# A change to a kernel

A Trainium2 kernel in raw Bass. Each change is traced through the code before it is run; then its result is given, and at the end why.

## The inputs

From the reference program:

~~~python
D_MODEL = 2048
BATCH = 1
SEQ = 256
DEPTH = 1
HEAD_DIM = 128
SB_HEADS = D_MODEL // (2 * HEAD_DIM)
RET_HEADS = D_MODEL // (2 * HEAD_DIM)
SB_WIDTH = SB_HEADS * HEAD_DIM
RET_WIDTH = RET_HEADS * HEAD_DIM
MIX_WIDTH = SB_WIDTH + RET_WIDTH
IN_WIDTH = 4 * SB_WIDTH + 4 * RET_WIDTH
Q_BLOCK = 128
RET_CHUNK = 128
ROPE_BASE = 10000.0
EPS = 1e-6
DEPTH_2 = 2
N_MEM = 256
SC_WIDTH = 1024
SC_KERNEL = 3
SSD_HEADS = 32
SSD_HEAD_DIM = 64
SSD_WIDTH = SSD_HEADS * SSD_HEAD_DIM
SSD_STATE = 128
SSD_GROUPS = 4
SSD_CONV = 4
SSD_CHUNK = 128
SSD_CONV_DIM = SSD_WIDTH + 2 * SSD_GROUPS * SSD_STATE
DT_MIN = 0.001
DT_MAX = 0.1
MLA_HEADS = 16
MLA_Q_RANK = 768
MLA_KV_RANK = 512
MLA_NOPE = 128
MLA_ROPE = 64
MLA_V = 128
MLA_WIDTH = MLA_HEADS * MLA_V
ROPE_THETA = 10000.0
MEM_HEADS = 4
MEM_HEAD_DIM = 128
MEM_WIDTH = MEM_HEADS * MEM_HEAD_DIM
EVEN_SPLITS = (SC_WIDTH, SC_WIDTH, SC_WIDTH, SC_WIDTH,
               SSD_WIDTH, SSD_CONV_DIM, SSD_HEADS, MEM_WIDTH, MEM_WIDTH)
def setup_inputs(seed=0):
    out = dict(first_inputs(seed))
    for name, value in second_inputs(seed + 1).items():
        if name != "x":
            out[name + "_2"] = value
    return out
def setup_inputs(seed=0):
    import zlib
    import numpy as np
    out = dict(_drawn_inputs(seed))
    spreads = {}
    factors = {'norm_gain': 3.391,
     'sb_q_gain': 8.0,
     'sb_k_gain': 8.0,
     'ret_norm_gain': 7.405,
     'mem_norm_w_2': 8.0,
     'ssd_conv_b_2': 7.192,
     'mem_k0_2': 4.096,
     'mem_v0_2': 3.28,
     'norm1_w_2': 6.436,
     'mla_q_norm_w_2': 8.0,
     'mla_kv_norm_w_2': 8.0,
     'mem_k1_2': 3.47,
     'mem_v1_2': 2.791}
    for name, (base, spread) in spreads.items():
        noise = np.random.default_rng([zlib.crc32(name.encode()), seed]).standard_normal(out[name].shape)
        drawn = base * np.exp(spread * noise) if base else spread * noise
        out[name] = __import__('jax').numpy.asarray(drawn.astype(out[name].dtype))
    for name, factor in factors.items():
        out[name] = (out[name] * factor).astype(out[name].dtype)
    return out
~~~

## The kernel

This version passes the check below. Parts that the changes do not touch are left out, as marked.

~~~python
from contextlib import ExitStack
import numpy as np
import concourse.bass as bass
from concourse import mybir
F32 = mybir.dt.float32
F32R = mybir.dt.float32r
I32 = mybir.dt.int32
ALU = mybir.AluOpType
ACT = mybir.ActivationFunctionType
AX = mybir.AxisListType.X
NP = 128
S = 256
KT = 16
HD = 128
D_MODEL = KT * NP
EPS = 1e-6
MASKED = -1.0e30
SLOTS, HIGH_SLOTS = 7, 5
AHEAD = 3
SETS = 2
# ... lines 21 to 34 left out
VEC, NVEC = layout(("c", 16), ("norm_gain", 16), ("b_ada", 48), ("ret_gain", 8), ("sb_q_gain", 1), ("sb_k_gain", 1),
# ... lines 36 to 38 left out
CON, NCON = layout(("ones", 128), ("ident", 128), ("rot64", 128), ("dup", 128), ("rotdup", 128), ("mask", 384),
                   ("inv_freq", 1))
CON1, NCON1 = layout(("neg_tri", 128), ("neg_ones", 128), ("rot128", 128), ("strict", 384), ("rel", 384),
                     ("cos", 256), ("sin", 256), ("log_gamma", 8))
SBQ, SBK, SBV, SBZ, RTQ, RTK, RTV, RTZ = (8 * i for i in range(8))
MEM_RAW, FIRST_CON, FIRST_WORK = 32, 64, 72
# ... lines 45 to 50 stand in the diff
Y3 = [24 + 2 * k for k in range(16)]
SCB, SCC, SCV, SCZ, SSZ, XS, SSB, SSC, MQ, MZ = 0, 8, 16, 24, 32, 48, 64, 68, 72, 76
XDT, DTP, SS_BUF, CUM, CONV_ACC, CONV_E, SCOL = 0, 16, 16, 22, 24, 28, 80
QT, KVT, CT, ZC, KR = 0, 24, 24, 56, 80
ANGLE, C_SQ, C_RS, C_H, ROPE_T = 36, 34, 44, 46, 68
NTILE = 81
# ... lines 57 to 73 stand in the diff
class Link:
    def __init__(self, eng, sem):
        self.eng, self.sem, self.n = eng, sem, 0
    def __call__(self, ins):
        self.n += 1
        ins.then_inc(self.sem, 1)
        self.eng.wait_ge(self.sem, self.n)
def at(start, n):
# ... lines 82 to 87 stand in the diff
    return src
def build(nc, io):
    with ExitStack() as ctx:
# ... lines 91 to 100 left out
        def sem(name):
            return ctx.enter_context(nc.semaphore(name))
        raw = sb("raw", [NP, SLOTS, 1024])
        w_lo = sb("w_lo", [NP, SLOTS, 1024], F32R, place=top[0] - SLOTS * 4096)
        w_hi = sb("w_hi", [NP, HIGH_SLOTS, 1024], F32R)
        xT = sb("xT", [NP, KT, S])
        kv_place = top[0]
        memkv = sb("memkv", [NP, 16, S])
        xA = sb("xA", [NP, KT, 2 * S], F32R)
        p_place = top[0]
        P = sb("P", [NP, NTILE, S])
        W = sb("W", [NP, 2048])
        vec = sb("vec", [NP, NVEC])
        con = sb("con", [NP, NCON])
# ... lines 115 to 117 left out
        col = sb("col", [NP, 24])
        def in_p(tile):
            return p_place + tile * S * 4
        mem_raw = P[:, MEM_RAW:MEM_RAW + KT, :]
        xM = sb("xM", [NP, KT, 2 * S], F32R, place=in_p(0))
# ... lines 123 to 131 left out
        hA, cqH, kvH, yMH = (x[:, :, 0:S] for x in (xA, xQ, xK, yM))
        lA, cqL, kvL, yML = (x[:, :, S:2 * S] for x in (xA, xQ, xK, yM))
        cum_hi = sb("cum_hi", [NP, S], F32R, place=in_p(CUM + 1))
        cum_lo = sb("cum_lo", [NP, S], F32R)
        ident_r = sb("ident_r", [NP, SSD_HEADS], F32R, place=in_p(SCOL) + 200 * 4)
        pos_i = sb("pos_i", [NP, S], I32, place=in_p(ANGLE + 6))
        psG = ctx.enter_context(nc.psum_tensor("psG", [NP, 2 * SETS, 512], F32))
        psH = ctx.enter_context(nc.psum_tensor("psH", [NP, 4, 512], F32))
        def V(name, i=0, n=1):
            return vec[:, at(VEC[name] + i, n)]
        def C(name, n=NP, rows=slice(0, NP)):
            return con[rows, CON[name]:CON[name] + n]
        def C1(name, n=NP):
            return con1[:, CON1[name]:CON1[name] + n]
# ... lines 146 to 151 stand in the diff
        loaded = {n: sem("loaded_" + n) for n in ("x", "vec", "con", "con1", "pos", "late")}
        mem_loaded = [sem(f"mem_loaded{i}") for i in range(4)]
        ada_loaded = [sem(f"ada_loaded{i}") for i in range(len(ADA_RING))]
        ada_used, stored = sem("ada_used"), sem("stored")
        act_step, dve_step = sem("act_step"), sem("dve_step")
        q = {n: sem(n) for n in (
# ... lines 158 to 164 stand in the diff
            "rp_red rp_tab rk_rot rk_done rq_rot rq_done cn_sq cn_ss cn_rs cn_h cn_hi cn_lo "
            "ml_s ml_mx ml_p ml_pn ml_t ml_pt ml_o ml_y zc_done m3_y m3_hi m3_lo f3_y f3_hi f3_lo fin_y"
        ).split()}
        def set_of(g, b):
            return SETS * ((g.b0 + b) % SETS)
# ... lines 170 to 182 left out
        def norm_ready(n):
            return lambda tiles: (q["nm_lo"], 16 * n + tiles)
        def heads_of_kv(col0, heads, kk):
            def src(block, chunk):
                w = io["w_ukv"][kk * NP * chunk:kk * NP * chunk + kk * NP, :].rearrange("(k p) (h n) -> p k h n", p=NP, n=256)
                h0 = heads * block + col0 // 256
                return w[:, :, h0:h0 + heads, col0 % 256:col0 % 256 + NP]
            return src
        h1 = dict(x=from_a, ready=norm_ready(1))
        def early(k0):
            return dict(x=lambda k: xA[:, k0 + k, :], ready=lambda tiles: (q["nm_lo"], 16 + k0 + tiles), adds=k0 > 0, per=8)
# ... lines 194 to 203 stand in the diff
        G_SBV0, G_SBV = (Gemm(8, 2, columns(w_in, 2048, 512, 2, row0=k0 * NP), cols=512, kk=2, tokens=copy_tokens(SBV),
                              **early(k0)) for k0 in (0, 8))
        G_RTV = Gemm(KT, 2, columns(w_in, 6144, 512, 2), cols=512, kk=2, tokens=copy_tokens(RTV), **h1)
        G_SBZ = Gemm(KT, 4, columns(w_in, 3072), dst=into(SBZ), **h1)
# ... lines 208 to 211 left out
        G_DT = Gemm(KT, 1, columns(w_in0, 9216, NP, 8), dst=lambda b: P[0:32, DTP:DTP + 1, :], cols=NP, kk=8, rows=32,
                    bias=vec[0:32, VEC["dt_bias"]:VEC["dt_bias"] + 1], **h2)
# ... lines 214 to 222 left out
        G_OUT0 = Gemm(28, 8, columns(io["w_out0"], 0), from_p(Y2),
                      ready=lambda tiles: (q["f2_lo"], tiles // 4), pair=True)
# ... lines 225 to 230 left out
        G_UQ = Gemm(6, 12, columns(io["w_uq"], 0, kk=3), lambda k: xQ[:, k, :], dst=into(QT), kk=3, pair=True,
                    ready=lambda tiles: (q["cn_lo"], tiles))
        from_k = dict(by_tile=True, x=lambda k: xK[:, k, :], ready=lambda tiles: (q["cn_lo"], 6 + tiles))
        G_UK = [Gemm(4, 2, heads_of_kv(1024 * u, 2, 4), **from_k,
                     dst=lambda b, u=u: P[:, KVT + 8 * u + 4 * b:KVT + 8 * u + 4 * b + 3:2, :]) for u in range(4)]
# ... lines 236 to 240 left out
        G_OUT1 = Gemm(20, 8, columns(io["w_out1"], 0), lambda k: from_p(Y3)(k) if k < KT else yM[:, k - KT, :],
                      ready=lambda tiles: (q["f3_lo"], tiles // 4) if tiles <= KT else (q["m3_lo"], 1), pair=True)
        ORDER = [*G_MEM, G_SBQK0, G_RTQK0, G_SBV0, G_SBQK, G_SBV, G_RTQK, G_RTV, G_SBZ, G_RTZ, G_OUT,
# ... lines 244 to 246 left out
        for i, g in enumerate(ORDER):
            if i:
                before = ORDER[i - 1]
# ... lines 250 to 253 left out
        CHUNKS = [(g, b, c) for g in ORDER for b, c in g.order]
        BLOCKS = [(g, b) for g in ORDER for b in range(g.blocks)]
# ... lines 256 to 258 left out
        PLACE, LOADS = {}, []
        for j, (kind, n) in enumerate(ITEMS):
            by_tile = CHUNKS[n][0].by_tile
            LOADS.append((LOADS[j - SLOTS] if j >= SLOTS else 0) + (CHUNKS[n][0].kk if by_tile else 1))
            PLACE[kind, n] = j
        ADA_SLOT = [m % len(ADA_RING) for m in range(2 * ADA_HALF)] + [m % GATE_RING for m in range(ADA_HALF)]
        ADA_BEFORE = [max([i for i in range(m) if ADA_SLOT[i] == ADA_SLOT[m]], default=None) for m in range(3 * ADA_HALF)]
        ADA_COUNT = [ADA_SLOT[:m + 1].count(ADA_SLOT[m]) for m in range(3 * ADA_HALF)]
        def arrived(eng, kind, n):
            j = PLACE[kind, n]
            eng.wait_ge(raw_loaded[j % SLOTS], 16 * LOADS[j])
        def landed(eng, g, blocks=None):
            eng.wait_ge(scalar_landed if g.by_scalar else vector_landed,
                        g.landed0 + (g.blocks if blocks is None else blocks))
        def products_done(eng, g, block=None):
# ... lines 274 to 284 stand in the diff
                kind, n = ITEMS[j]
                if j >= SLOTS:
                    sp.wait_ge(chunk_used, ITEMS[j - SLOTS][1] + 1)
                _, b, c = CHUNKS[n]
                src, out = g.src(b, c), low(n, raw).rearrange("p (k n) -> p k n", k=g.kk)
                if g.by_tile:
                    for k in range(g.kk):
# ... lines 292 to 297 stand in the diff
        def split_hi(act, n):
            arrived(act, "weight", n)
            if n >= HIGH_SLOTS:
                act.wait_ge(chunk_used, n + 1 - HIGH_SLOTS)
            nc.scalar.activation(high(n), low(n, raw), ACT.Copy).then_inc(hi_ready, 1)
        def split_lo(dve, n):
            dve.wait_ge(hi_ready, n + 1)
            nc.vector.tensor_tensor(low(n), low(n, raw), high(n), ALU.subtract).then_inc(lo_ready, 1)
        def run_split(eng, split, g, hook, hook_first, block_done):
            for i, (b, c) in enumerate(g.order):
# ... lines 308 to 310 left out
                if g.c0 + i + AHEAD < len(CHUNKS):
                    split(eng, g.c0 + i + AHEAD)
# ... lines 313 to 320 stand in the diff
            bank = set_of(g, b)
            return psG[0:g.rows, bank:bank + g.parts, half * S:half * S + S]
        def take_product(act, g, b):
            if g.residual or g.adds:
                return
            products_done(act, g, b)
            if g.tokens:
# ... lines 328 to 344 stand in the diff
                hi, lo = high(n), low(n)
                s, p = g.position(i)
                for kk in range(g.kk):
                    k = g.kk * c + kk
                    first, end = k == 0, k == g.kt - 1
                    x = g.x(k)
                    if g.tokens:
                        w = slice(kk * 512, kk * 512 + 512)
                        for h in range(2):
                            out = psG[:, bank + h, :]
                            x_hi, x_lo = x[:, h * NP:h * NP + NP], x[:, S + h * NP:S + h * NP + NP]
                            nc.tensor.matmul(out, x_hi, hi[:, w], start=first, stop=False)
# ... lines 357 to 366 stand in the diff
                        hook(s, p)
                hook(s, p + 1)
# ... lines 369 to 378 left out
        gate_3_buf = memkv[:, 0:4, :].rearrange("p t s -> p (t s)")
        def gate_buf(g):
            return tiles(SBK + 4 * (g % 2), 4)
# ... lines 382 to 388 stand in the diff
            return W[:, 1024 + t % 4 * S:1024 + t % 4 * S + S]
        def mem_p(n):
            return P[:, SCB:SCB + 2, :] if n < MEM_HEADS else W[:, 512:1024].rearrange("p (b s) -> p b s", b=2)
# ... lines 392 to 401 left out
            return QT + 3 * (n // 2) + n % 2
        block = ctx.enter_context(nc.Block())
# ... lines 404 to 415 stand in the diff
                    sp.wait_ge(q["ada_cols"], 2)
                    sp.dma_start(con1[:, :], io["con1"]).then_inc(loaded["con1"], 16)
            out = io["out"].rearrange("(t p) s -> p t s", p=NP)
            for g in range(4):
                sp.wait_ge(q["fin_y"], 4 * g + 4)
                sp.dma_start(out[:, 4 * g:4 * g + 4, :], P[:, 4 * g:4 * g + 4, :]).then_inc(stored, 16)
# ... lines 422 to 439 stand in the diff
            pool.wait_ge(q["sb_y"], 4)
            pool.wait_ge(loaded["con1"], 16)
            landed(pool, G_RTQK)
# ... lines 443 to 455 left out
            pool.dma_start(C("dup", S), io["con"][:, CON["dup"]:CON["dup"] + S]).then_inc(loaded["late"], 16)
            add_squares(3)
            landed(pool, G_OUT0)
            pool.dma_start(pos_i[:, :], io["pos"]).then_inc(loaded["pos"], 16)
            pool.dma_start(C("mask", 384), io["mask_odd"]).then_inc(loaded["late"], 16)
            add_squares(4)
        @block.scalar
        def _(act):
            f = nc.scalar.activation
            link = Link(act, act_step)
            def exp_ln_tables():
                act.add_instruction(mybir.InstLoadActFuncSet(name=nc.get_next_instruction_name(), ins=[], outs=[],
# ... lines 468 to 474 stand in the diff
                f(norm_squares(n, g).rearrange("p (t s) -> p t s", t=4), src[:, 4 * g:4 * g + 4, :], ACT.Square)\
                 .then_inc(q["nm_sq"], 1)
# ... lines 477 to 485 left out
            def norm_inverse_root(n):
                act.wait_ge(q["nm_ss"], 4 * n + 4)
                f(norm_root_of(n), psH[:, norm_bank(n), 0:S], ACT.Ln, scale=1.0 / D_MODEL, bias=EPS)\
                 .then_inc(q["nm_ln"], 1)
                act.wait_ge(q["nm_ln"], n + 1)
# ... lines 491 to 498 stand in the diff
                        f(x_hi, norm_h(t), ACT.Identity, bias=shift[:, t:t + 1]).then_inc(q["nm_hi"], 1)
            def gained_hi(n, t, gain):
                f(hA[:, t, :], xT[:, t, :], ACT.Copy, scale=gain[:, t:t + 1]).then_inc(q["nm_hi"], 1)
# ... lines 502 to 522 left out
            def norm_root(dst, src, width, name, value):
                link(f(dst, src, ACT.Ln, scale=1.0 / width, bias=EPS))
                f(dst, dst, ACT.Exp, scale=-0.5).then_inc(q[name], value)
# ... lines 526 to 532 left out
            def first():
                for n in range(AHEAD):
                    split_hi(act, n)
            def run(g, hook=no_hook, hook_first=True, before_taken=lambda: None):
                def block_done(b):
                    before_taken()
                    take_product(act, g, b)
# ... lines 540 to 556 stand in the diff
            def half_norm(half, step):
                norm_hi(1, mod, range(8 * half + 3 * step, 8 * half + min(8, 3 * step + 3)))
            def early_hook(unit):
# ... lines 560 to 573 left out
            def sb_hook(n, p):
# ... lines 575 to 579 left out
                if p == 3:
                    act.wait_ge(q["sb_ssq"], n + 1)
                    f(sb_a.rearrange("p (b s) -> p b s", b=2), psH[:, BB:BC + 1, :], ACT.Ln, scale=1.0 / HD,
                      bias=EPS).then_inc(q["sb_ln"], 1)
                    act.wait_ge(q["sb_ln"], n + 1)
                    f(sb_a, sb_a, ACT.Exp, scale=-0.5).then_inc(q["sb_rs"], 1)
                if p == 9:
                    act.wait_ge(q["sb_az"], n + 1)
                    f(sb_sp, sb_sp, ACT.Exp, scale=-1.0).then_inc(q["sb_e"], 1)
                    act.wait_ge(q["sb_e"], n + 1)
                    f(sb_sp, sb_sp, ACT.Ln, bias=1.0).then_inc(q["sb_l"], 1)
# ... lines 591 to 594 left out
            act.wait_ge(loaded["con1"], 16)
            run(G_RTV, lambda b, p: sb_hook(2 + b, p), before_taken=lambda: act.wait_ge(ada_used, 3 * ADA_HALF))
            def rt_hook(n, p):
                if p == 3:
                    act.wait_ge(q["rt_rot"], n + 1)
                    for h in range(2):
                        f(rt_d[:, h * 384:h * 384 + 384], C1("rel", 384), ACT.Exp,
                          scale=con1[:, CON1["log_gamma"] + 2 * n + h:CON1["log_gamma"] + 2 * n + h + 1]).then_inc(q["rt_D"], 1)
# ... lines 603 to 812 left out
            def hi_3(g):
                act.wait_ge(q["f3_y"], g + 1)
                for u in range(2):
                    t = QT + 3 * (2 * g + u)
                    f(y_parts(Y3, 4 * g + 2 * u, 2)[0], P[:, t:t + 2, :], ACT.Copy).then_inc(q["f3_hi"], 1)
            def zc_hook(b, p):
                mla_hook(4 * b + p // 4, p % 4)
                if b == 0:
# ... lines 821 to 824 left out
                    if p == 12:
                        act.wait_ge(q["m3_y"], 1)
                        f(yMH, P[:, MQ:MQ + 4, :], ACT.Copy).then_inc(q["m3_hi"], 1)
# ... lines 828 to 854 left out
        def _(dve):
            v = nc.vector
            link = Link(dve, dve_step)
            def norm_step(n, src, gain, shift, t, t0, t1):
                lag = 2
                if t < t1:
                    if t >= 4:
                        dve.wait_ge(q["nm_lo"], 16 * n + t - 3)
                    v.scalar_tensor_tensor(out=norm_h(t), in0=src[:, t, :], scalar=gain[:, t:t + 1], in1=norm_root_of(n),
                                           op0=ALU.mult, op1=ALU.mult).then_inc(q["nm_h"], 1)
# ... lines 865 to 880 stand in the diff
                                       op0=ALU.mult, op1=ALU.subtract).then_inc(q["nm_lo"], 1)
            def gained_hook(n, gemm, gain):
# ... lines 883 to 896 left out
            def first():
# ... lines 898 to 903 left out
            def add_product(g, b, gate):
                if g.by_scalar:
                    return
                if g.copied:
# ... lines 908 to 914 stand in the diff
                        ins = v.tensor_tensor(out, out, root, ALU.mult)
                        if g.bias is not None:
# ... lines 917 to 921 left out
                if g.tokens:
                    out, bank = g.tokens(b), set_of(g, b)
                    v.tensor_tensor(out, psG[:, bank:bank + 2, :], out, ALU.add).then_inc(vector_landed, 1)
                    return
                x = g.dst(b) if g.dst else xT[:, 2 * b:2 * b + 2, :]
                for half in range(2):
                    src = product(g, b, half)
# ... lines 929 to 941 left out
            link(v.tensor_scalar(col[:, 0:1], V("sb_q_gain"), float(HD) ** -0.5, None, ALU.mult))
            def ada_add(m):
                half, k, part = ADA_ORDER[m]
                dve.wait_ge(ada_loaded[ADA_SLOT[m]], 16 * ADA_COUNT[m])
                src, out = ada_ring[ADA_SLOT[m]][:, :], ada_sum[:, part, :] if part < 2 else gate_sum[:, :]
                if k == 0 and half:
                    dve.wait_ge(q["ada_cols" if part < 2 else "gate_cols"], 1)
                if k == 0:
                    v.tensor_scalar(out, src, silc[:, k:k + 1], None, ALU.mult).then_inc(ada_used, 1)
                else:
# ... lines 952 to 959 stand in the diff
                    return x.rearrange("p (c t) -> p c t", c=2)[:, :, 8 * half:8 * half + 8]
                link(v.tensor_tensor(cols(mod[:, 0:32]), cols(psH[:, BD, 0:32]), cols(V("b_ada", 0, 32)), ALU.add))
                link(v.scalar_tensor_tensor(out=gs[:, 8 * half:8 * half + 8], in0=mod[:, 16 + 8 * half:24 + 8 * half], scalar=1.0,
                                            in1=V("norm_gain", 8 * half, 8), op0=ALU.add, op1=ALU.mult))
            def half_norm(half, step):
                if step == 0:
                    modulation(half)
                    dve.wait_ge(q["nm_rs"], 2)
                for t in (range(0, 4), range(4, 7), range(7, 10))[step]:
                    norm_step(1, xT, gs, mod, 8 * half + t, 8 * half, 8 * half + 8)
# ... lines 970 to 982 stand in the diff
                            half_norm(half, u - (units - 3))
                return hook
            for i, g in enumerate(G_MEM):
# ... lines 986 to 1002 left out
            dve.wait_ge(loaded["con1"], 16)
# ... lines 1004 to 1006 left out
            def sb_hook(n, p):
# ... lines 1008 to 1011 left out
                    v.scalar_tensor_tensor(out=sb_qk[:, 512:1024], in0=tiles(n * 2 + SBK, 2), scalar=V("sb_k_gain"),
                                           in1=sb_a[:, 512:1024], op0=ALU.mult, op1=ALU.mult).then_inc(q["sb_qk"], 1)
                if p == 8:
                    dve.wait_ge(q["sb_z"], n + 1)
                    v.tensor_tensor(heads(sb_z, 2), psH[:, BB:BC + 1, 0:384], strict2, ALU.add).then_inc(q["sb_zs"], 1)
# ... lines 1017 to 1076 left out
                v.tensor_tensor(y, y, z, ALU.mult).then_inc(q["f1_yz"], 1)
# ... lines 1078 to 1081 left out
                v.tensor_tensor(y, y, gate_buf(g), ALU.mult).then_inc(q["f1_y"], 1)
            def lo_1(g):
                dve.wait_ge(q["f1_hi"], g + 1)
                hi, lo = y_parts(Y1, 4 * g, 4)
                v.tensor_tensor(lo, P[:, GATED1[g][0]:GATED1[g][0] + 4, :], hi, ALU.subtract).then_inc(q["f1_lo"], 1)
# ... lines 1087 to 1113 left out
            def dt_hook(bb, p):
                t, e, da = (P[0:32, DTP + i, :] for i in range(3))
                cum = P[0:32, CUM, :]
                if bb == 0 and p == 1:
                    landed(dve, G_DT)
                    v.scalar_tensor_tensor(out=e, in0=t, scalar=-1.0, in1=t, op0=ALU.mult, op1=ALU.max).then_inc(q["dt_abs"], 1)
                if bb == 0 and p == 6:
                    dve.wait_ge(q["dt_ln"], 1)
# ... lines 1122 to 1126 left out
                    v.tensor_scalar(e[:, 0:NP], cum[:, 0:NP], cum[:, NP - 1:NP], -1.0, ALU.subtract, ALU.mult)\
                     .then_inc(q["dt_cum"], 1)
                if bb == 0 and p == 13:
                    dve.wait_ge(q["cum_hi"], 1)
                    v.tensor_tensor(cum_lo[0:SSD_HEADS, :], P[0:SSD_HEADS, CUM, :], cum_hi[0:SSD_HEADS, :],
# ... lines 1132 to 1138 stand in the diff
                    if tap == 1:
                        dve.wait_ge(q["cv_acc"], n * 4 + 4)
                    else:
                        dve.wait_ge(q["cv_tap"], n * 12 + 4 * (tap - 1))
                    for j in range(4):
                        acc = P[:, CONV_ACC + j, tap:S]
                        src = P[:, n * 4 + XS + j, 0:S - tap]
# ... lines 1146 to 1165 left out
            def ssd_hook(g, p):
                if p == 1:
                    dve.wait_ge(q["ss_G"], g + 1)
                    v.tensor_tensor(ss_g, psH[:, BA, 0:384], C("mask", 384), ALU.mult).then_inc(q["ss_gm"], 1)
# ... lines 1170 to 1427 left out
            dve.wait_ge(q["nm_rs"], 6)
# ... lines 1429 to 1432 left out
        def _(pe):
            mm = nc.tensor.matmul
# ... lines 1435 to 1437 left out
            def sum_squares(n, groups=range(4)):
                for g in groups:
                    added = g < 3
                    if added:
                        pe.wait_ge(q["nm_pre"], 3 * n + g + 1)
                    else:
                        pe.wait_ge(q["nm_sq"], 4 * n + g + 1)
                    for j in range(1 if added else 4):
                        ins = mm(psH[:, norm_bank(n), 0:S], ones, norm_squares(n, g)[:, j * S:j * S + S],
                                 start=g == 0 and j == 0, stop=g == 3 and j == 3)
                    ins.then_inc(q["nm_ss"], 1)
# ... lines 1449 to 1459 left out
            def modulation_columns(half):
                pe.wait_ge(ada_used, ADA_HALF * (half + 1))
                ada_columns(ada_sum[:, 0, :], 8 * half, None)
                ada_columns(ada_sum[:, 1, :], KT + 8 * half, "ada_cols", first=False)
# ... lines 1464 to 1475 stand in the diff
            def early_hook(u0):
                def hook(b, p):
                    if u0 + 8 * b + p // 2 == EARLY_UNITS - 4 and p % 2:
# ... lines 1479 to 1485 left out
            pe.wait_ge(loaded["con1"], 16)
            def sb_hook(n, p):
                if p == 2:
# ... lines 1489 to 1492 left out
                    mm(psH[:, BC, :], ones, sb_a[:, 512:1024], start=True, stop=True).then_inc(q["sb_ssq"], 1)
# ... lines 1494 to 1500 left out
                if p == 12:
                    pe.wait_ge(q["sb_sp"], n + 1)
                    for h, bank in ((0, BA), (1, BD)):
                        sp = sb_sp[:, h * 384:h * 384 + 384]
# ... lines 1505 to 1734 left out
    con = {
        "ones": np.ones((NP, NP)), "ident": np.eye(NP), "rot64": rot64, "dup": np.where(p == n % 64, 1.0, 0.0),
        "rotdup": np.where(p < 64, np.concatenate([rot64[:, 0:64], rot64[:, 0:64]], 1), 0.0),
        "mask": np.concatenate([past, np.ones((NP, NP)), past], 1),
        "inv_freq": np.float32(10000.0) ** (-(p % 32).astype(np.float32) / np.float32(32)),
    }
# ... lines 1741 to 1759 left out
def kernel(**inputs):
# ... lines 1761 to 1763 left out
    def by_feature(x):
        return x.reshape(-1, NP).T
    def taps(x):
        return x.reshape(x.shape[0], -1, NP).transpose(2, 1, 0).reshape(NP, -1)
    def by_head(x):
# ... lines 1769 to 1775 stand in the diff
        by_feature(np.repeat(a["ssd_d_2"], 64)), by_head(a["ssd_dt_bias_2"]), by_head(a["ssd_a_log_2"])], axis=1)
    pairs = a["mla_w_uq_2"].reshape(-1, MLA_HEADS // 2, 2, 192)
# ... lines 1778 to 1780 left out
    con, con1, mask_odd = constants()
# ... lines 1782 to 1790 left out
    given, io = {}, {}
    for name, x in arrays.items():
        x = np.ascontiguousarray(x)
        given["in_" + name] = x
        io[name] = nc.dram_tensor("in_" + name, x.shape, mybir.dt.from_np(x.dtype), kind="ExternalInput").ap()
    io["out"] = nc.dram_tensor("out_0", (KT * NP, S), F32, kind="ExternalOutput").ap()
# ... lines 1797 to 1799 left out
~~~

## The check

Each version is built for the chip and then run in the instruction-level simulator with its race detector on. The run must end, and the outputs must be finite and agree with the reference within bounds. A version can fail by a data race, a semaphore race, a deadlock, NaN or inf, wrong values, a read of memory that it has not written, or a refusal by the build. The simulator fills memory that was never written with NaN and refuses most reads of bytes that still belong to an earlier tile. The race detector takes semaphore waits and drains, with what follows from them, as order. Queue order serves between TensorE's matmuls and transposes, except in the row-tile case below; on another engine it does not order a compute instruction's write after an earlier compute instruction's read, whatever the distance. It also counts as data races, when nothing orders them, two engines on one PSUM bank and 32-partition quadrant, reads included; two matmuls from different row tiles of one tiling mode into one bank and quadrant; and two Pool instructions in which different Q7 cores both read or both write the same 16 partitions, the cores being counted from each operand's start partition. A wait on an engine's compute instruction covers its earlier compute instructions. Most reads of SBUF or PSUM bytes last written under another tensor's name are refused, padding included.

## Change 1, to the kernel above

~~~diff
--- before.py
+++ after.py
@@ -45,6 +45,7 @@
 ADA_SUM, ADA_RING, GATE_SUM = 64, (48, 52, 56, 60, 72, 76), 60
 ADA_HALF = 32
 MEM_UNITS, EARLY_UNITS = 32, 40
+MEM_ROOT = 80
 GATE_RING = 3
 Y1 = [16 + 2 * k for k in range(8)] + [2 * k for k in range(4)] + [48 + 2 * k for k in range(4)]
 Y2 = [32 + 2 * k for k in range(12)] + [64 + 2 * k for k in range(4)] + [56 + 2 * k for k in range(4)] + [8 + 2 * k for k in range(8)]
@@ -57,17 +58,18 @@
 BA, BB, BC, BD = range(4)
 class Gemm:
     def __init__(self, kt, blocks, src, x, dst=None, cols=256, kk=4, ready=None, tokens=None, pair=False, rows=NP,
-                 bias=None, by_tile=False, adds=False, per=None, norm=None):
+                 bias=None, by_tile=False, adds=False, per=None, norm=None, wide=False):
         self.kt, self.blocks, self.src, self.x, self.dst, self.cols, self.kk = kt, blocks, src, x, dst, cols, kk
         self.ready, self.tokens, self.rows, self.bias, self.by_tile = ready, tokens, rows, bias, by_tile
         self.residual = dst is None and tokens is None
         self.adds, self.per, self.norm = adds, per or kt // 2, norm
         self.copied, self.by_scalar = not adds and bool(dst), not adds and bool(tokens)
-        self.chunks, self.parts = kt // kk, cols // NP
-        self.order = [(b, c) for b in range(blocks) for c in range(self.chunks)]
+        self.chunks, self.parts, self.wide = kt // kk, cols // NP, wide
+        self.order = [(b, c) for b in range(1 if wide else blocks) for c in range(self.chunks)]
         if pair:
             self.order[0:2 * self.chunks] = [(b, c) for c in range(self.chunks) for b in range(2)]
-        self.last = [self.order.index((b, self.chunks - 1)) for b in range(blocks)]
+        self.last = [self.chunks - 1 if wide else self.order.index((b, self.chunks - 1)) for b in range(blocks)]
+        self.elements = kk * cols * (blocks if wide else 1)
         self.c0 = self.b0 = self.landed0 = self.copied0 = 0
     def position(self, i):
         return i // self.per, 2 * (i % self.per)
@@ -82,6 +84,10 @@
     return slice(start, start + n) if isinstance(start, int) else bass.ds(start, n)
 def rows(w, row, n, col, cols):
     return w[row:row + n * NP, col:col + cols].rearrange("(k p) n -> p k n", p=NP)
+def rows_behind(w, row0):
+    def src(block, chunk):
+        return w[row0:row0 + KT * NP, :].rearrange("(p t) n -> p t n", t=KT)[:, 2 * chunk:2 * chunk + 2, :]
+    return src
 def columns(w, col0, cols=256, kk=4, row0=0):
     def src(block, chunk):
         return rows(w, row0 + kk * NP * chunk, kk, col0 + block * cols, cols)
@@ -146,6 +152,7 @@
         def tiles(t, n=1):
             return P[:, at(t, n), :].rearrange("p t s -> p (t s)")
         ones, ident = C("ones"), C("ident")
+        mem_root_col = col[:, 16:18]
         raw_loaded = [sem(f"raw_loaded{i}") for i in range(SLOTS)]
         hi_ready, lo_ready, chunk_used, copied = sem("hi_ready"), sem("lo_ready"), sem("chunk_used"), sem("copied")
         vector_landed, scalar_landed = sem("vector_landed"), sem("scalar_landed")
@@ -158,7 +165,7 @@
             "gate_log gate_lsig gate_sig silc_e ada_cols gate_cols nm_sq nm_pair nm_pre nm_ss nm_ln nm_rs nm_h nm_hi nm_lo "
             "sb_sq sb_ssq sb_ln sb_rs sb_qk sb_z sb_zs sb_az sb_e sb_l sb_sp sb_S sb_arg sb_w sb_o sb_y "
             "rt_t0 rt_rot rt_s rt_qk rt_D rt_z rt_at rt_o rt_os rt_mu rt_xc rt_sq rt_var rt_ln rt_rs rt_y "
-            "f1_yz f1_y f1_hi f1_lo dt_abs dt_ln dt_cum cum_hi cum_lo dt_T dt_col "
+            "f1_yz f1_y f1_hi f1_lo dt_abs dt_ln dt_cum cum_hi cum_lo dt_T mem_col "
             "cv_acc cv_tap cv_a cv_e cv_l cv_b cv_s cv_done xt xd_done "
             "ss_G ss_gm ss_cb ss_arg ss_exp ss_M ss_y ss_o yb_y yb_sq yb_ss yb_rs yb_done "
             "ma_s ma_mx ma_p ma_pn ma_t ma_pt ma_o ma_y sc_cv sc_tap sc_done f2_y f2_hi f2_lo "
@@ -194,10 +201,10 @@
         w_in, mem_w = io["w_in"], io["mem_w"]
         G_MEM = []
         for i in range(2):
-            at0 = dict(x=lambda k: xM[:, k, :], ready=norm_ready(0))
-            G_MEM += [Gemm(KT, 2, columns(mem_w, 0, row0=2 * i * KT * NP), dst=lambda b, i=i: memkv[:, 8 * i + 2 * b:8 * i + 2 * b + 2, :],
-                           pair=i == 0, **at0),
-                      Gemm(KT, 1, columns(mem_w, 0, 512, 2, row0=(2 * i + 1) * KT * NP), cols=512, kk=2,
+            at0 = dict(x=lambda k: xM[:, k, :], ready=norm_ready(0), kk=2, norm=0)
+            G_MEM += [Gemm(KT, 2, rows_behind(mem_w, 2 * i * KT * NP), dst=lambda b, i=i: memkv[:, 8 * i + 2 * b:8 * i + 2 * b + 2, :],
+                           wide=True, **at0),
+                      Gemm(KT, 1, rows_behind(mem_w, (2 * i + 1) * KT * NP), cols=512,
                            tokens=by_head(memkv[:, 8 * i + 4:8 * i + 8, :]), **at0)]
         G_SBQK0, G_SBQK = (Gemm(8, 8, columns(w_in, 0, row0=k0 * NP), dst=into(SBQ), pair=True, **early(k0)) for k0 in (0, 8))
         G_RTQK0, G_RTQK = (Gemm(8, 8, columns(w_in, 4096, row0=k0 * NP), dst=into(RTQ), **early(k0)) for k0 in (0, 8))
@@ -274,11 +281,11 @@
             eng.wait_ge(chunk_used, g.c0 + (len(g.order) if block is None else g.last[block] + 1))
         def high(n):
             g = CHUNKS[n][0]
-            return w_hi[:, n % HIGH_SLOTS, 0:g.kk * g.cols]
+            return w_hi[:, n % HIGH_SLOTS, 0:g.elements]
         def low(n, t=None):
             g = CHUNKS[n][0]
-            return (w_lo if t is None else t)[:, PLACE["weight", n] % SLOTS, 0:g.kk * g.cols]
-        def load_weights(sp, g):
+            return (w_lo if t is None else t)[:, PLACE["weight", n] % SLOTS, 0:g.elements]
+        def load_weights(sp, g, behind=None):
             j = PLACE["weight", g.c0]
             end = PLACE["weight", g.c0 + len(g.order)] if g is not ORDER[-1] else len(ITEMS)
             for j in range(j, end):
@@ -292,6 +299,8 @@
                         sp.dma_start(out[:, k, :].rearrange("p (h n) -> p h n", n=NP), src[:, k]).then_inc(raw_loaded[j % SLOTS], 16)
                 else:
                     sp.dma_start(out, src).then_inc(raw_loaded[j % SLOTS], 16)
+                if behind:
+                    behind(c)
         def ada_rows(k, part, half):
             c0 = D_MODEL * part + D_MODEL // 2 * half
             return io["w_ada"][NP * k:NP * k + NP, c0:c0 + D_MODEL // 2]
@@ -313,8 +322,9 @@
                 if not hook_first:
                     hook(s, p)
                 hook(s, p + 1)
-                if i == g.last[b]:
-                    block_done(b)
+                for block in range(g.blocks):
+                    if i == g.last[block]:
+                        block_done(block)
         def no_hook(b, p):
             pass
         def product(g, b, half):
@@ -328,17 +338,22 @@
                 out, src = g.tokens(b), psG[:, set_of(g, b):set_of(g, b) + 2, :]
                 if len(out.shape) == 4:
                     src = src.rearrange("p h (t d) -> p h t d", t=4)
+                if g.norm is not None:
+                    nc.scalar.activation(out[:, 0], src[:, 0], ACT.Copy, scale=mem_root_col[:, 0:1])
+                    nc.scalar.activation(out[:, 1], src[:, 1], ACT.Copy, scale=mem_root_col[:, 1:2]).then_inc(scalar_landed, 1)
+                    return
                 nc.scalar.activation(out, src, ACT.Copy).then_inc(scalar_landed, 1)
-            elif g.bias is None or g.norm:
+            elif g.bias is None or g.norm is not None:
                 nc.scalar.activation(g.dst(b), product(g, b, 0), ACT.Copy).then_inc(copied, 1)
             else:
                 nc.scalar.activation(g.dst(b), product(g, b, 0), ACT.Identity, bias=g.bias).then_inc(copied, 1)
         def run_products(pe, g, hook=no_hook):
             for i, (b, c) in enumerate(g.order):
                 n, bank = g.c0 + i, set_of(g, b)
-                if c == 0 and g.b0 + b >= SETS:
-                    before, block = BLOCKS[g.b0 + b - SETS]
-                    landed(pe, before, block + 1)
+                for a in range(2 if g.wide else 1):
+                    if c == 0 and g.b0 + b + a >= SETS:
+                        before, block = BLOCKS[g.b0 + b + a - SETS]
+                        landed(pe, before, block + 1)
                 if g.ready:
                     pe.wait_ge(*g.ready(g.kk * (c + 1)))
                 pe.wait_ge(lo_ready, n + 1)
@@ -357,10 +372,12 @@
                             nc.tensor.matmul(out, x_hi, lo[:, w], start=False, stop=False)
                             last = nc.tensor.matmul(out, x_lo, hi[:, w], start=False, stop=end)
                     else:
-                        for f in range(g.parts):
-                            w = slice(kk * g.cols + f * NP, kk * g.cols + f * NP + NP)
-                            nc.tensor.matmul(psG[:, bank + f, :], hi[:, w], x, start=first, stop=False)
-                            last = nc.tensor.matmul(psG[:, bank + f, S:2 * S], lo[:, w], x[:, 0:S], start=False, stop=end)
+                        width = g.elements // g.kk
+                        for f in range(width // NP):
+                            w = slice(kk * width + f * NP, kk * width + f * NP + NP)
+                            to = set_of(g, b + f // g.parts) + f % g.parts
+                            nc.tensor.matmul(psG[:, to, :], hi[:, w], x, start=first, stop=False)
+                            last = nc.tensor.matmul(psG[:, to, S:2 * S], lo[:, w], x[:, 0:S], start=False, stop=end)
                     if kk == g.kk - 1:
                         last.then_inc(chunk_used, 1)
                     if 2 * kk + 2 == g.kk:
@@ -382,7 +399,7 @@
         def norm_squares(n, g):
             return W[:, (g % 2) * 1024:(g % 2) * 1024 + 1024]
         def norm_root_of(n):
-            return C("dup", S) if n == 2 else W[:, 1536:1536 + S] if n == 3 else W[:, 0:S]
+            return (P[:, MEM_ROOT, :], W[:, 0:S], C("dup", S), W[:, 1536:1536 + S], W[:, 0:S])[n]
         def norm_bank(n):
             return BB if n == 1 else BA
         def norm_h(t):
@@ -404,12 +421,17 @@
         @block.sync
         def _(sp):
             sp.dma_start(vec[:, :], io["vec"]).then_inc(loaded["vec"], 16)
-            for g in range(4):
-                sp.dma_start(mem_raw[:, 4 * g:4 * g + 4, :], io["memT"].rearrange("(t p) s -> p t s", p=NP)[:, 4 * g:4 * g + 4, :])\
+            def load_memory(g):
+                sp.dma_start(mem_raw[:, 4 * g:4 * g + 4, :], io["memT"].rearrange("(p t) s -> p t s", t=KT)[:, 4 * g:4 * g + 4, :])\
                   .then_inc(mem_loaded[g], 16)
-            sp.dma_start(con[:, :], io["con"]).then_inc(loaded["con"], 16)
+            def beside_first(c):
+                if c in (1, 3, 4):
+                    load_memory((1, 3, 4).index(c) + 1)
+                if c == 6:
+                    sp.dma_start(con[:, :], io["con"]).then_inc(loaded["con"], 16)
+            load_memory(0)
             for g in ORDER:
-                load_weights(sp, g)
+                load_weights(sp, g, beside_first if g is G_MEM[0] else None)
                 if g is G_MEM[0]:
                     sp.dma_start(xT[:, :, :], io["xT"].rearrange("(t p) s -> p t s", p=NP)).then_inc(loaded["x"], 16)
                 if g is G_SBQK:
@@ -422,18 +444,20 @@
             sp.wait_ge(stored, 64)
         @block.gpsimd
         def _(pool):
-            def add_squares(n):
-                for g in range(3):
+            def add_squares(n, groups=range(3)):
+                for g in groups:
                     a = norm_squares(n, g)
                     pool.wait_ge(q["nm_sq"], 4 * n + g + 1)
                     nc.gpsimd.tensor_tensor(a[:, 0:512], a[:, 0:512], a[:, 512:1024], ALU.add).then_inc(q["nm_pair"], 1)
                     pool.wait_ge(q["nm_pair"], 3 * n + g + 1)
                     nc.gpsimd.tensor_tensor(a[:, 0:S], a[:, 0:S], a[:, S:512], ALU.add).then_inc(q["nm_pre"], 1)
-            add_squares(0)
+            pool.wait_ge(mem_loaded[1], 16)
             for m, (half, k, part) in enumerate(ADA_ORDER):
                 slot = ADA_SLOT[m]
-                if m == 20:
-                    add_squares(1)
+                if m in (6, 7, 9):
+                    add_squares(0, [(6, 7, 9).index(m)])
+                if m in (12, 14, 17):
+                    add_squares(1, [(12, 14, 17).index(m)])
                 if ADA_BEFORE[m] is not None:
                     pool.wait_ge(ada_used, ADA_BEFORE[m] + 1)
                 pool.dma_start(ada_ring[slot][:, :], ada_rows(k, part, half)).then_inc(ada_loaded[slot], 16)
@@ -468,7 +492,7 @@
                                                              act_func_set_id=EXP_LN_TABLES))
             exp_ln_tables()
             def norm_square(n, g, src):
-                if n and g == 0:
+                if n > 1 and g == 0:
                     act.wait_ge(q["nm_lo"], 16 * n)
                 if g >= 2:
                     act.wait_ge(q["nm_ss"], 4 * n + g - 1)
@@ -491,8 +515,8 @@
                 f(norm_root_of(n), norm_root_of(n), ACT.Exp, scale=-0.5).then_inc(q["nm_rs"], 1)
             def norm_hi(n, shift=None, tiles=range(KT)):
                 for t in tiles:
-                    act.wait_ge(q["nm_h"], 16 * n + t + 1)
-                    x_hi = (hA if n else xM)[:, t, 0:S]
+                    act.wait_ge(q["nm_h"], t + 1)
+                    x_hi = hA[:, t, 0:S]
                     if shift is None:
                         f(x_hi, norm_h(t), ACT.Copy).then_inc(q["nm_hi"], 1)
                     else:
@@ -540,17 +564,29 @@
                 run_split(act, split_hi, g, hook, hook_first, block_done)
             act.wait_ge(loaded["vec"], 16)
             f(silc[:, :], V("c", 0, 16), ACT.Exp, scale=-1.0).then_inc(q["silc_e"], 1)
-            for g in range(4):
+            def mem_hi(g):
                 act.wait_ge(mem_loaded[g], 16)
-                norm_square(0, g, mem_raw)
+                for t in range(4 * g, 4 * g + 4):
+                    f(xM[:, t, 0:S], mem_raw[:, t, :], ACT.Copy, scale=V("mem_norm", t)).then_inc(q["nm_hi"], 1)
+            def mem_root():
+                norm_inverse_root(0)
+                act.wait_ge(q["mem_col"], 1)
+                f(mem_root_col, psH[:, BC, 0:2], ACT.Copy).then_inc(q["mem_col"], 1)
+                act.wait_ge(q["mem_col"], 2)
+            mem_hi(0)
             first()
-            norm_inverse_root(0)
-            norm_hi(0)
             def mem_hook_1(unit):
-                if unit in (6, 8, 11, 13):
+                if unit in (0, 2, 4):
+                    mem_hi(unit // 2 + 1)
+                if unit in (0, 1, 3, 5):
+                    norm_square(0, (0, 1, 3, 5).index(unit), mem_raw)
+                if unit == 7:
+                    mem_root()
+                if unit == 8:
                     act.wait_ge(loaded["x"], 16)
-                    norm_square(1, (6, 8, 11, 13).index(unit), xT)
-                if unit == 18:
+                if unit in (8, 10, 12, 14):
+                    norm_square(1, (8, 10, 12, 14).index(unit), xT)
+                if unit == 19:
                     norm_inverse_root(1)
                 if unit >= MEM_UNITS - 3:
                     half_norm(0, unit - (MEM_UNITS - 3))
@@ -865,16 +901,12 @@
                 if t >= t0 + lag:
                     u = t - lag
                     dve.wait_ge(q["nm_hi"], 16 * n + u + 1)
-                    x = (xA if n else xM)[:, u, :]
+                    x = xA[:, u, :]
                     if shift is None:
                         v.tensor_tensor(x[:, S:2 * S], norm_h(u), x[:, 0:S], ALU.subtract).then_inc(q["nm_lo"], 1)
                     else:
                         v.scalar_tensor_tensor(out=x[:, S:2 * S], in0=norm_h(u), scalar=shift[:, u:u + 1],
                                                in1=x[:, 0:S], op0=ALU.add, op1=ALU.subtract).then_inc(q["nm_lo"], 1)
-            def norm(n, src, gain):
-                dve.wait_ge(q["nm_rs"], n + 1)
-                for t in range(KT + 2):
-                    norm_step(n, src, gain, None, t, 0, KT)
             def gained_lo(n, t, gain):
                 dve.wait_ge(q["nm_hi"], 16 * n + t + 1)
                 v.scalar_tensor_tensor(out=lA[:, t, :], in0=xT[:, t, :], scalar=gain[:, t:t + 1], in1=hA[:, t, :],
@@ -908,7 +940,7 @@
                     dve.wait_ge(copied, g.copied0 + b + 1)
                     out = g.dst(b)
                     ins = v.tensor_tensor(out, product(g, b, 1), out, ALU.add)
-                    if g.norm:
+                    if g.norm is not None:
                         link(ins)
                         dve.wait_ge(*((q["nm_rs"], 5) if g in G_ZC else (q["nm_rs"], g.norm + 1)))
                         root = (moved_root if g in G_ZC else norm_root_of(g.norm))[0:g.rows].unsqueeze(1).broadcast_to([g.rows, g.parts, S])
@@ -952,8 +984,13 @@
                     dve.wait_ge(ada_used, m - (m < 2 * ADA_HALF))
                     v.scalar_tensor_tensor(out=out, in0=src, scalar=silc[:, k:k + 1], in1=out, op0=ALU.mult,
                                            op1=ALU.add).then_inc(ada_used, 1)
+            def mem_lo(g):
+                for t in range(4 * g, 4 * g + 4):
+                    dve.wait_ge(q["nm_hi"], t + 1)
+                    v.scalar_tensor_tensor(out=xM[:, t, S:2 * S], in0=mem_raw[:, t, :], scalar=V("mem_norm", t),
+                                           in1=xM[:, t, 0:S], op0=ALU.mult, op1=ALU.subtract).then_inc(q["nm_lo"], 1)
+            mem_lo(0)
             first()
-            norm(0, mem_raw, V("mem_norm", 0, 16))
             def modulation(half):
                 dve.wait_ge(q["ada_cols"], half + 1)
                 def cols(x):
@@ -970,13 +1007,18 @@
             def ada_units(units):
                 done = [0]
                 for u in range(units):
-                    done.append(done[-1] + (u < units - 4) + (units == MEM_UNITS and u < 4) - (units == EARLY_UNITS and u % 9 == 8))
+                    if units == MEM_UNITS:
+                        done.append(done[-1] + (4 <= u < units - 3) + (4 <= u < units - 3 and u % 4 == 0))
+                    else:
+                        done.append(done[-1] + (u < units - 4) - (u % 9 == 8))
                 return done
             def ada_hook(u0, units, half):
                 done = ada_units(units)
                 def hook(b, p):
                     if p % 2 == 0:
                         u = u0 + 8 * b + p // 2
+                        if units == MEM_UNITS and u in (0, 2, 4):
+                            mem_lo(u // 2 + 1)
                         for m in range(done[u], done[u + 1]):
                             ada_add(ADA_HALF * half + m)
                         if u >= units - 3:
@@ -1132,7 +1174,7 @@
                                     ALU.subtract).then_inc(q["cum_lo"], 1)
                 if bb == 0 and p == 11:
                     dve.wait_ge(q["dt_T"], 1)
-                    v.tensor_copy(P[:, SCOL, 0:160], psH[:, BA, 0:160]).then_inc(q["dt_col"], 1)
+                    v.tensor_copy(P[:, SCOL, 0:160], psH[:, BA, 0:160])
             def conv_hook(n, p):
                 if p in (1, 3, 5):
                     tap = (p + 1) // 2
@@ -1464,12 +1506,22 @@
             def gate_columns(half):
                 pe.wait_ge(ada_used, 2 * ADA_HALF + KT * (half + 1))
                 ada_columns(gate_sum[:, :], 32 + 8 * half, "gate_cols")
-            pe.wait_ge(loaded["con"], 16)
-            sum_squares(0)
             def mem_tail_hook(i, p):
-                if (i, p) in ((1, 5), (1, 9), (1, 15), (2, 3)):
-                    sum_squares(1, [((1, 5), (1, 9), (1, 15), (2, 3)).index((i, p))])
-                if 8 * i + p // 2 == MEM_UNITS - 4 and p % 2:
+                u = 8 * i + p // 2
+                if p % 2 == 0:
+                    return
+                if u == 3:
+                    pe.wait_ge(loaded["con"], 16)
+                if u in (3, 4, 5, 6):
+                    sum_squares(0, [u - 3])
+                if u == 7:
+                    pe.wait_ge(q["nm_rs"], 1)
+                    for h in range(2):
+                        ins = mm(psH[:, BC, h:h + 1], norm_root_of(0)[:, h * NP:h * NP + NP], ident[:, 0:1], start=h == 0, stop=h == 1)
+                    ins.then_inc(q["mem_col"], 1)
+                if u in (10, 12, 14, 16):
+                    sum_squares(1, [(10, 12, 14, 16).index(u)])
+                if u == MEM_UNITS - 4:
                     modulation_columns(0)
             for i, g in enumerate(G_MEM):
                 run_products(pe, g, lambda b, p: mem_tail_hook(i, p))
@@ -1769,7 +1821,7 @@
         return np.pad(x.reshape(-1, 1), ((0, NP - x.size), (0, 0)))
     vec = np.concatenate([
         by_feature(a["c"]), by_feature(a["norm_gain"]), by_feature(a["b_ada"]), by_feature(a["ret_norm_gain"]),
-        by_feature(a["sb_q_gain"]), by_feature(a["sb_k_gain"]), by_feature(a["mem_norm_w_2"]),
+        by_feature(a["sb_q_gain"]), by_feature(a["sb_k_gain"]), a["mem_norm_w_2"].reshape(NP, -1),
         by_feature(a["norm0_w_2"]), by_feature(a["norm1_w_2"]), by_feature(a["final_norm_w_2"]),
         by_feature(a["mla_q_norm_w_2"]), by_feature(a["mla_kv_norm_w_2"]), taps(a["sc_conv_w_2"]),
         taps(a["ssd_conv_w_2"]), by_feature(a["ssd_conv_b_2"]), by_feature(a["ssd_norm_w_2"]),
~~~

### Trace

1. Hunks in order.
- `MEM_ROOT = 80`: one P tile.
- `Gemm` gains `wide`, which alters `order`, `last` and `elements`.
- `rows_behind`: weight rows taken as `(p t)`.
- `mem_root_col = col[:, 16:18]`.
- Semaphore name `dt_col` becomes `mem_col`.
- `G_MEM`: kk=2, norm=0, K products wide.
- `high`/`low` use `elements`; `load_weights` gets `behind`.
- `run_split` loops over blocks; `take_product` scales tokens.
- `run_products` writes two sets when wide.
- `norm_root_of` becomes a tuple.
- SP interleaves memory, con and weight loads; Pool interleaves squares and ada loads.
- ACT: `mem_hi`, `mem_root`, a new hook; `nm_h` counts from 0.
- DVE: `mem_lo`, a new ada schedule; `norm` removed.
- The `dt_col` increment is removed.
- PE: a new tail hook writing psH BA, BB, BC, BD.
- `vec`: mem_norm layout.

2. Shapes. Wide: elements = 2·256·2 = 1024, exactly one slot of raw, `w_lo` and `w_hi`. `rows_behind` gives [128, 2, 512], and `out` with k=2 is [128, 2, 512]. Token: 2·512 = 1024 as well. Row p·16+t pairs with `memT` `(p t)` and with `mem_norm` reshaped to (128, 16), so products sum over the same features. Chunks: 16/2 = 8 per Gemm, `per` = 8, so four Gemms fill 32 units; `last` = [7, 7].

3. PSUM sets. `to = set_of(g, b + f // g.parts) + f % g.parts`. G_MEM[0], b0=0: f=0..3 gives banks 0,1,2,3. G_MEM[1], b0=2: set 0, waiting on BLOCKS[0]. G_MEM[2], b0=3: banks 2,3 then 0,1; a=0 waits on BLOCKS[1], a=1 on BLOCKS[2], the token block. G_MEM[3], b0=5: set 1, waiting on BLOCKS[3]. Every reuse has its `landed` wait. For an ordinary Gemm `elements // kk` = cols and f // parts = 0, so nothing moves.

4. Can the startup lock? SP issues weights 0..6 without waiting, with memory groups 1, 2, 3 after c=1, 3, 4 and con after c=6; weight 7 waits for `chunk_used` 1. Chunk 0 needs `nm_lo` 2, from `mem_lo(0)` after `mem_hi(0)`, and lo_ready 1 from `first()`. All are available, so xT is issued too.

5. Squares of norm 0.
- PE after chunk 3 needs con and `nm_pre` 1. Pool does group 0 at m=6, before that m's wait on `ada_used`, with `nm_sq` 1 from ACT unit 0.
- Group 1 at m=7 must pass m=6, `ada_used` ≥ 1, given by DVE unit 4. DVE reaches it after splits no later than n=7, and `split_hi(7)` needs `chunk_used` 3 and, behind ACT's unit 3, `nm_ss` 1, which group 0 gives.
- Group 2 at m=9 must pass m=8, `ada_used` ≥ 3: unit 4 adds two, unit 5 one. Even if unit 5 follows split n=8, ACT needs only `chunk_used` 4, and its unit 5 needs `nm_ss` 2, which group 1 gives.
- Group 3: PE after chunk 6 needs `nm_sq` 4 from ACT unit 5.
- Chunks 3, 5, 6 need `nm_lo` 8, 12, 14, supplied by `mem_lo` at units 0, 2, 4. No cycle.

6. Root. ACT unit 7 waits `nm_ss` 4, writes P[:, 80], increments `nm_rs`. PE after chunk 7 (split n=7 already made) waits `nm_rs` 1 and writes psH BC columns 0 and 1. The matmul against `ident[:, 0:1]` gives out[m] = root[0, m], the token's root. Is column 1 accumulated onto stale data? h=0 has start and clears the bank's bits; the Trainium skill's PSUM page says a later matmul without first_mm overwrites where the bit is clear. ACT waits `mem_col` 1, copies, waits 2. ACT's increment cannot precede PE's, so neither wait has two ways to be met.

7. DVE multiplies the K product by `norm_root_of(0)` after `nm_rs` 1; `copied` orders ACT's PSUM read before DVE's. Token Copies run at units 15 and 31, after the wait on `mem_col` 2; bank h holds token half h, matching column h. Two increments have become one, on the second Copy; the check counts a wait on it as covering the first. Whether left-out lines also use `col[:, 16:18]` or tile 80 during the MEM phase cannot be seen. In the printed lines the ring occupies 48..63 and 72..79, the sums 64..71, xM 0..31 and mem_raw 32..47.

8. W reuse. `if n > 1 and g == 0` drops the wait for n=1. Does ACT unit 8 overwrite squares still being read? Unit 7 waited `nm_ss` 4, after PE's reads of all four groups, and PE had waited on Pool's writes. The root now lies outside W, so no DVE reader of the old W[:, 0:S] remains. Groups 2 and 3 wait `nm_ss` 5 and 6.

9. Norm 1. Pool m=12 passes m=11 with `ada_used` 6 (DVE unit 8 reaches 7); m=14 passes 13 with 8 (unit 9); m=17 passes 16 with 11 (unit 12 reaches 12). PE sums at 10, 12, 14, 16; ACT squares at 8, 10, 12, 14. ACT unit 12 needs the sum at 10 and unit 14 the sum at 12; splits run three chunks ahead, so PE gets there. ACT unit 19 waits `nm_ss` 8, given after chunk 16.

10. Ada total: units 4..28 are 25, plus one each at 4, 8, …, 28, seven: 32 = `ADA_HALF`. PE at u=28 waits 32, DVE unit 29 waits `ada_cols` 1. The last load, m=31, needs `ada_used` 26, already met by then.

11. Counts. `nm_hi` and `nm_lo` still get 16 from the memory, so 16·n offsets hold. `nm_h` gets none from it, and `norm_hi` now waits t+1, matching norm 1 as its first user. DVE reads vec and mem_raw after `nm_hi`, behind ACT's DMA waits. `norm is not None` handles index 0 at all three uses.

12. `dt_col`: the printed lines have no wait on it; a hidden use would break the build, but none is shown.

13. The riskiest new access is ACT overwriting W at unit 8; `act.wait_ge(q["nm_ss"], 4 * n + 4)` in `norm_inverse_root(0)` closes it. The next, the Pool–DVE–PE–ACT ring over `ada_used`, advances in every trip run. The forecast is a pass, with residual doubt about hidden uses of tile 80, `col` and `dt_col`.

Verdict before the run: it passes the check (chance of passing: 81 in 100).

### Result

The version passed the check.

## Why change 1 passed

A near version deadlocked:

~~~text
DeadlockException: Deadlock detected!
simulate(): machine quiescent with 20 timeline(s) still parked — deadlock:
  core 0 I-1346: parked on SemWait { wait: SyncWait { sync_type: semaphore, id: 129, ant_name: Some("ada_used"), wait_mode: sem_ge_imm, wait_value: Some(33), wait_reg: None }, receive_overhead_ns: 8 }
  core 0 I-164: parked on SemWait { wait: SyncWait { sync_type: semaphore, id: 109, ant_name: Some("chunk_used"), wait_mode: sem_ge_imm, wait_value: Some(33), wait_reg: None }, receive_overhead_ns: 0 }
[cut]
~~~

From that version to this one:

~~~diff
--- before.py
+++ after.py
@@ -516,5 +516,5 @@
             def norm_hi(n, shift=None, tiles=range(KT)):
                 for t in tiles:
-                    act.wait_ge(q["nm_h"], 16 * n + t + 1)
+                    act.wait_ge(q["nm_h"], t + 1)
                     x_hi = hA[:, t, 0:S]
                     if shift is None:
~~~

The easiest place to break was the `nm_h` count. Removing DVE's `norm` takes away the 16 increments that the memory norm gave that semaphore, while `nm_hi` and `nm_lo` keep theirs through `mem_hi` and `mem_lo`. The line that keeps it right is `act.wait_ge(q["nm_h"], t + 1)`.

The near version kept `16 * n + t + 1`, so norm 1 tile 0 asked for 17. By the code, DVE's `half_norm` step 0 raises `nm_h` for t = 0, 1, 2 to 3, then at u = 0 waits for `nm_hi` 17, which only that blocked ACT stream would supply. A wait beyond what the remaining increments can reach never ends; this rule comes from the code.

The printed part of the message does not name the `nm_h` wait. Its two printed parks fit downstream: `ada_used` at 33 is likely Pool reloading a ring slot after the 32 adds of half 0 (m = 38 follows m = 32 in its slot), and `chunk_used` at 33 is likely SP waiting for the first chunk beyond the 32 of `G_MEM`. PE cannot do that chunk, because it needs `nm_lo` above 16. The two versions differ only in that wait.

On a chip. No chip run of this version is shown, and a pass in the simulator leaves that open.

The trace in hindsight. Step 11 decided it: "`nm_h` gets none from it, and `norm_hi` now waits t+1" is the very count the near version got wrong. One sentence of step 7 is false: "Two increments have become one". The old token path was one Copy with one increment; the change makes it two Copies with still one increment, on the second. The step's conclusion, that a wait on it covers the first Copy, holds. Steps 5, 9 and 10 recount correctly: `ada_used` thresholds 1 and 3, then 6, 8 and 11, and 25 + 7 = 32 adds. The final weighing put W reuse and the `ada_used` ring first, where the near version shows `nm_h` was the sharper edge. The doubts in steps 7, 12 and 13 rested on left-out lines; the pass settles them for the checker: no hidden use of tile 80 or `col[:, 16:18]` collides, and no hidden `dt_col` breaks the build.

To carry over. When a change removes one producer of a counted semaphore, recount every later absolute wait on that semaphore separately from its sister semaphores, whose increments may have been kept elsewhere.
